# A change to a kernel

A Trainium2 kernel in Tile for eight cores. Each change is traced through the code before it is run; then its result is given, and at the end why.

## The inputs

From the reference program:

~~~python
D_MODEL = 1024
BATCH = 1
SEQ = 2048
DEPTH = 1
S5_WIDTH = D_MODEL
S5_GROUP = 16
S5_GROUPS = S5_WIDTH // S5_GROUP
S5_STATE = 64
SSD_HEAD_DIM = 64
SSD_WIDTH = D_MODEL
SSD_HEADS = SSD_WIDTH // SSD_HEAD_DIM
SSD_GROUPS = 2
SSD_STATE = 128
SSD_CONV = 4
SSD_CHUNK = 128
SSD_CONV_DIM = SSD_WIDTH + 2 * SSD_GROUPS * SSD_STATE
MIX_WIDTH = S5_WIDTH + SSD_WIDTH
IN_PROJ = S5_WIDTH + SSD_WIDTH + SSD_CONV_DIM + SSD_HEADS
IN_SPLITS = (S5_WIDTH, S5_WIDTH + SSD_WIDTH, S5_WIDTH + SSD_WIDTH + SSD_CONV_DIM)
FFN_HIDDEN = ((8 * D_MODEL + 3 * 256 - 1) // (3 * 256)) * 256
EPS = 1e-6
kernel_name = 'hybrid_s5_ssd_parallel_heads'
_first_inputs = setup_float32
_narrow_inputs = setup_float32
~~~

## The kernel

This version passes the check below.

~~~python
import functools
import math
import numpy as np
import concourse.bass as bass
from concourse import mybir
from concourse.libnrt import PhysicalAddress, get_dma_mask_from_physical, logical_to_physical_core_id
from concourse.kernels.custom_comms.operand import DstId, remote_transfer
from concourse.kernels.custom_comms.mesh import (
    tile_mesh_allgather_device,
    tile_mesh_alltoall_device,
)
ACT = mybir.ActivationFunctionType
ALU = mybir.AluOpType
F32 = mybir.dt.float32
BF = mybir.dt.bfloat16
ALL = ("core_a", "core_b", "hbm")
GROUPS = [list(range(8))]
EPS = 1e-6
TWO_PI = 2.0 * math.pi
C1 = 6.28125
C2 = TWO_PI - C1
MAGIC = 12582912.0
PI_F = 3.1415925
TURN = 6.283185
NB4 = 19
def input_shard_spec():
    g = (None, ALL, None)
    return {
        "s5_lam_re": g,
        "s5_lam_im": g,
        "s5_log_step": (None, ALL),
        "s5_b_re": (None, ALL, None, None),
        "s5_b_im": (None, ALL, None, None),
        "s5_c_re": (None, ALL, None, None),
        "s5_c_im": (None, ALL, None, None),
        "s5_d": (None, ALL),
    }
def kernel(tc, ins, outs):
    nc = tc.nc
    import ml_dtypes
    out = outs[0]
    V, S, G, T = nc.vector, nc.scalar, nc.gpsimd, nc.tensor
    ar = np.arange(128)
    ident_np = np.eye(128, dtype=np.float32)
    u_np = (ar[:, None] <= ar[None, :]).astype(np.float32)
    sl_np = (ar[:, None] > ar[None, :]).astype(np.float32)
    cbf = nc.inline_tensor(
        np.concatenate([ident_np, u_np, sl_np, np.ones((128, 128), np.float32)], axis=1).astype(ml_dtypes.bfloat16),
        name="const_bf",
    )
    kv = np.zeros((128, 17 + 16 + 128 + 66 + 66), np.float32)
    kv[:, 0:17] = np.arange(17)
    kv[:, 17:33] = 15 - np.arange(16)
    kv[:, 33:161] = np.arange(128)
    top = ar < 64
    o = 161
    for a, b, steps in ((0.25, 0.5, kv[0, 0:17]), (0.5, 0.75, kv[0, 0:17]), (0.25, 0.0, kv[0, 17:33]), (0.5, 0.25, kv[0, 17:33])):
        n = len(steps)
        kv[:, o : o + n] = steps
        kv[:, o + 66 : o + 66 + n] = np.where(top, a, b)[:, None]
        o += n
    cf = nc.inline_tensor(np.concatenate([kv, u_np, np.ones((128, 128), np.float32), sl_np], axis=1), name="const_f")
    NKV = kv.shape[1]
    pt = np.zeros((8, 16), np.float32)
    for r in range(8):
        pt[r, 0:8] = np.arange(8) < r
        pt[r, 8] = r > 0
    ptab = nc.inline_tensor(pt, name="pid_tab")
    pools = []
    order = tc.manual_schedule(engines={mybir.EngineType.PE, mybir.EngineType.Activation, mybir.EngineType.DVE, mybir.EngineType.Pool, mybir.EngineType.SP})
    order.__enter__()
    def sb(name, bufs=1):
        p = tc.sbuf_pool(name=name, bufs=bufs)
        pools.append(p)
        return p.__enter__()
    cst = sb("cst")
    wp = sb("wp", 6)
    act = sb("act")
    prm = sb("prm")
    ps = tc.psum_pool(name="ps", bufs=5)
    psp = ps.__enter__()
    pt_ = tc.psum_pool(name="pst", bufs=2)
    ptp = pt_.__enter__()
    pa_ = tc.psum_pool(name="psa", bufs=1)
    pap = pa_.__enter__()
    turn = [0, 0]
    def mm():
        turn[0] += 1
        return psp.tile([128, 512], F32, name="mm", tag=f"mm{turn[0] % 5}", bufs=1)
    def tp():
        turn[1] += 1
        return ptp.tile([128, 1024], BF, name="tp", tag=f"tp{turn[1] % 2}", bufs=1)
    def b4(name, shape=(128, 2, 1024), dt=BF):
        return act.tile(list(shape), dt, name=name, tag="b4", bufs=NB4)
    def c2(name, shape=(128, 1024), dt=BF):
        return act.tile(list(shape), dt, name=name, tag="c2", bufs=5)
    def k1(name):
        return act.tile([128, 256], F32, name=name, tag="k1", bufs=5)
    def take(gen, n):
        for _ in range(n):
            if next(gen, gen) is gen:
                return
    def drain(gen):
        for _ in gen:
            pass
    nhalf = cst.tile([128, 4], F32, name="nhalf")
    G.memset(nhalf[:], -0.5)
    ss = act.tile([128, 3], F32, name="ss")
    G.memset(ss[:], 0.0)
    warm = act.tile([128, 1], F32, name="warm")
    V.memset(warm[:], 0.0)
    hp = prm.tile([128, 1], F32, name="hp")
    V.memset(hp[:], math.pi / 2)
    S.activation(warm[:], warm[:], ACT.Exp)
    wz = act.tile([128, 512], BF, name="wz")
    V.memset(wz[:], 0.0)
    pz_ = mm()
    for _ in range(8):
        T.matmul(pz_[:], wz[:, 0:128], wz[:], start=True, stop=True)
    W3 = b4("W3", (128, 8, 256))
    V.memset(W3[:], 0.0)
    pid = nc.sync.partition_id()
    x = ins["x"]
    xr = b4("xr")
    for t in range(2):
        nc.sync.dma_start(out=xr[:, t, :], in_=x[0, bass.ds(pid * 256 + t * 128, 128), :])
    win = ins["w_in"][0].rearrange("(k p) n -> p k n", p=128)
    def wtile(src, cols, parts=1):
        t = wp.tile([128, 8, 512], BF, name="w")
        n = 8 // parts
        for i in range(parts):
            nc.sync.dma_start(out=t[:, i * n : i * n + n, 0:cols], in_=src[:, i * n : i * n + n, :])
        return t
    w_u = [wtile(win[:, :, 0:512], 512, 2)]
    xh = c2("xh", (3, 1024))
    nc.sync.dma_start(out=xh[:], in_=x[0, bass.ds((pid * 256 + 2045) % 2048, 3), :])
    ptb = cst.tile([128, 16], F32, name="ptb")
    nc.sync.dma_start(out=ptb[:], in_=ptab[bass.ds(pid, 1), :].to_broadcast([128, 16]))
    w_u.append(wtile(win[:, :, 512:1024], 512, 2))
    cfb = cst.tile([128, NKV + 384], F32, name="cfb")
    nc.gpsimd.dma_start(out=cfb[:, 0:NKV], in_=cf[:, 0:NKV])
    cb = cst.tile([128, 512], BF, name="cb")
    nc.scalar.dma_start(out=cb[:], in_=cbf[:, :])
    ident, umask, slow, ones = cb[:, 0:128], cb[:, 128:256], cb[:, 256:384], cb[:, 384:512]
    off = {"norm_mix": 0, "s5_lam_re": 8, "s5_lam_im": 16, "ssd_conv_w": 24, "ssd_conv_b": 72}
    offB = {"s5_norm": 0, "ssd_norm": 8, "norm_ffn": 16, "s5_b_glu": 24}
    vecN = act.tile([24, 128], BF, name="vecN")
    vecA = act.tile([60, 128], BF, name="vecA")
    vecB = act.tile([32, 128], BF, name="vecB")
    def rows(ap):
        return ap.rearrange("(r c) -> r c", c=128)
    nc.scalar.dma_start(out=vecN[0:8, :], in_=rows(ins["norm_mix"][0]))
    for nm in ("s5_lam_re", "s5_lam_im"):
        o = off[nm]
        nc.scalar.dma_start(out=vecN[o : o + 8, :].rearrange("r (d n) -> r d n", d=2), in_=ins[nm][0].unsqueeze(1).to_broadcast([8, 2, 64]))
    stb = prm.tile([128, 8], BF, name="stb")
    nc.gpsimd.dma_start(out=stb[:], in_=ins["s5_log_step"][:, :].to_broadcast([128, 8]))
    nc.gpsimd.dma_start(out=vecA[48:60, :], in_=rows(ins["ssd_conv_b"][0]))
    nc.gpsimd.dma_start(out=vecA[0:48, :], in_=rows(ins["ssd_conv_w"][0].rearrange("k c -> (k c)")))
    uf, onesf, slf = (cfb[:, NKV + 128 * i : NKV + 128 * i + 128] for i in range(3))
    rowb = cst.tile([1, 1568], BF, name="rowb")
    nc.gpsimd.dma_start(out=rowb[:, 1536:1552], in_=ins["ssd_dt_bias"][:, :])
    hb = cst.tile([128, 32], BF, name="hb")
    nc.gpsimd.dma_start(out=hb[:, 0:16], in_=ins["ssd_a_log"][:, :].to_broadcast([128, 16]))
    Bp = prm.tile([128, 2, 8, 16], BF, name="Bp")
    for i, nm in enumerate(("s5_b_re", "s5_b_im")):
        for d in range(2):
            nc.sync.dma_start(out=Bp[d * 64 : d * 64 + 64, i], in_=ins[nm][0].rearrange("g p h -> p g h"))
    Cn = prm.tile([128, 2, 128], BF, name="Cn")
    for i, nm in enumerate(("s5_c_re", "s5_c_im")):
        nc.sync.dma_start(out=Cn[:, i, :].rearrange("r (d n) -> r d n", d=2), in_=ins[nm][0].rearrange("g h p -> (g h) p").unsqueeze(1).to_broadcast([128, 2, 64]))
    wdt = cst.tile([128, 8, 16], BF, name="wdt")
    nc.sync.dma_start(out=wdt[:], in_=win[:, :, 3584:3600])
    w_x = [None] * 3
    for i in (2, 0):
        if i == 0:
            nc.sync.dma_start(out=cfb[:, NKV:], in_=cf[:, NKV:])
        w_x[i] = wtile(win[:, :, 2048 + i * 512 : 2048 + (i + 1) * 512], 512)
    dsk = prm.tile([16, 128], BF, name="dsk")
    nc.sync.dma_start(out=dsk[:], in_=ins["s5_d"][:, :].to_broadcast([16, 128]))
    nc.sync.dma_start(out=rowb[:, 0:1536], in_=ins["ssd_conv_b"][:, :])
    nc.sync.dma_start(out=hb[:, 16:32], in_=ins["ssd_d"][:, :].to_broadcast([128, 16]))
    gates = prm.tile([1, 8, 8], BF, name="gates")
    def gate(i, src):
        nc.sync.dma_start(out=gates[:, i, :], in_=src)
    junk = act.tile([128, 1024], BF, name="junk")
    step = prm.tile([128, 8], F32, name="step")
    for t in range(2):
        S.activation(junk[:], xr[:, t, :], ACT.Square, accum_out=ss[:, t : t + 1])
        if t == 0:
            S.activation(step[:], stb[:], ACT.Exp)
    rs = act.tile([128, 3], F32, name="rs")
    vt = cst.tile([128, 84], F32, name="vt")
    pv = tp()
    T.transpose(pv[:, 0:24], vecN[:], ident[0:24, 0:24])
    V.tensor_copy(out=vt[:, 0:24], in_=pv[:, 0:24])
    vt2 = cst.tile([128, 32], F32, name="vt2")
    def vcol(nm, i):
        return vt[:, off[nm] + i : off[nm] + i + 1] if nm in off else vt2[:, offB[nm] + i : offB[nm] + i + 1]
    xhn = c2("xhn", (3, 1024))
    xnT = b4("xnT", (128, 8, 260))
    xT = b4("xT", (128, 8, 256))
    xg = b4("xg", (128, 8, 256))
    rb = b4("rb", (128, 1024), F32)
    rsb = rb[:, 384:640]
    G.memset(rb[:, 0:128], 1.0)
    px = [tp(), tp()]
    for t in range(2):
        for k in range(8):
            o = (k % 4) * 256 + t * 128
            T.transpose(px[k // 4][:, o : o + 128], xr[:, t, k * 128 : (k + 1) * 128], ident)
    for _ in range(3):
        T.matmul(pz_[:], wz[:, 0:128], wz[:], start=True, stop=True)
    for k in range(4):
        V.tensor_scalar(xg[:, k, :], px[0][:, k * 256 : k * 256 + 256], vcol("norm_mix", k), None, ALU.mult)
        S.activation(xg[:, 4 + k, :], px[1][:, k * 256 : k * 256 + 256], ACT.Copy, scale=vcol("norm_mix", 4 + k))
    V.tensor_scalar(rs[:, 0:2], ss[:, 0:2], 1.0 / 1024, EPS, ALU.mult, ALU.add)
    G.tensor_tensor(rs[:, 0:2], rs[:, 0:2], nhalf[:, 0:2], ALU.pow)
    for i in range(2):
        V.tensor_copy(out=xT[:, i * 2 : i * 2 + 2, :].rearrange("p a b -> p (a b)"), in_=px[0][:, i * 512 : i * 512 + 512])
        S.copy(out=xT[:, 4 + i * 2 : 6 + i * 2, :].rearrange("p a b -> p (a b)"), in_=px[1][:, i * 512 : i * 512 + 512])
    for t in range(2):
        V.tensor_scalar(rb[:, 128 + t * 128 : 256 + t * 128], ident, rs[:, t : t + 1], None, ALU.mult)
    N = {}
    sph = c2("sph")
    cph = c2("cph")
    def s5_params():
        lr = vt[:, 8:16]
        li = vt[:, 16:24]
        e1 = prm.tile([128, 8], F32, name="e1")
        ang = prm.tile([128, 8], F32, name="ang")
        V.tensor_mul(ang[:], li, step[:])
        V.tensor_mul(e1[:], lr, step[:])
        mag = prm.tile([128, 8, 33], F32, name="mag")
        kvec = cfb[:, 0:33].unsqueeze(1).to_broadcast([128, 8, 33])
        V.tensor_tensor(mag[:], e1[:].unsqueeze(2).to_broadcast([128, 8, 33]), kvec, ALU.mult)
        yield
        S.activation(mag[:], mag[:], ACT.Exp)
        sm = prm.tile([128, 8], F32, name="sm")
        th = prm.tile([128, 8], F32, name="th")
        V.tensor_scalar(sm[:], ang[:], 1.0 / TWO_PI, MAGIC, ALU.mult, ALU.add)
        V.tensor_scalar(sm[:], sm[:], MAGIC, None, ALU.subtract)
        V.scalar_tensor_tensor(th[:], sm[:], -C1, ang[:], ALU.mult, ALU.add)
        yield
        V.scalar_tensor_tensor(th[:], sm[:], -C2, th[:], ALU.mult, ALU.add)
        V.tensor_scalar(th[:], th[:], PI_F, -PI_F, ALU.min, ALU.max)
        tht = prm.tile([128, 8], F32, name="tht")
        V.tensor_scalar(tht[:], th[:], 1.0 / TWO_PI, None, ALU.mult)
        args = prm.tile([128, 8, 66], F32, name="args")
        G.tensor_tensor(args[:], tht[:].unsqueeze(2).to_broadcast([128, 8, 66]), cfb[:, 161:227].unsqueeze(1).to_broadcast([128, 8, 66]), ALU.mult)
        G.tensor_tensor(args[:], args[:], cfb[:, 227:293].unsqueeze(1).to_broadcast([128, 8, 66]), ALU.add)
        yield
        t16 = prm.tile([128, 8], F32, name="t16")
        V.tensor_scalar(t16[:], tht[:], 16.0, None, ALU.mult)
        V.tensor_scalar(sm[:], t16[:], MAGIC, MAGIC, ALU.add, ALU.subtract)
        V.tensor_tensor(t16[:], t16[:], sm[:], ALU.subtract)
        phi = b4("phi", (128, 8, 128), F32)
        prn = b4("prn", (128, 1024), F32)
        pf = phi[:].rearrange("p g c -> p (g c)")
        G.tensor_tensor(phi[:], t16[:].unsqueeze(2).to_broadcast([128, 8, 128]), cfb[:, 33:161].unsqueeze(1).to_broadcast([128, 8, 128]), ALU.mult)
        yield
        af = args[:].rearrange("p a b -> p (a b)")
        rnd = b4("rnd", (128, 528), F32)
        V.tensor_scalar(rnd[:], af, MAGIC, MAGIC, ALU.add, ALU.subtract)
        V.tensor_tensor(af, af, rnd[:], ALU.subtract)
        sc = prm.tile([128, 16, 8], F32, name="sc")
        sn, cs, nr, q0 = (sc[:, i, :] for i in range(4))
        S.activation(warm[:], warm[:], ACT.Silu)
        S.activation(sn, th[:], ACT.Sin)
        S.activation(q0, th[:], ACT.Abs)
        S.activation(cs, q0, ACT.Sin, bias=hp[:], scale=-1.0)
        S.activation(af, af, ACT.Sin, scale=TURN)
        lam = vt[:, 8:24].rearrange("p (a g) -> p a g", a=2)
        den2, den, ee, pr, cc = (sc[:, 4:6, :], sc[:, 6, :], sc[:, 7:10, :], sc[:, 10:14, :], sc[:, 14:16, :])
        V.tensor_mul(den2, lam, lam)
        V.tensor_add(den, den2[:, 0], den2[:, 1])
        V.reciprocal(den, den)
        V.tensor_scalar(prn[:], pf, MAGIC, MAGIC, ALU.add, ALU.subtract)
        G.tensor_tensor(pf, pf, prn[:], ALU.subtract)
        yield
        m1 = mag[:, :, 1]
        V.tensor_tensor(nr, cs, m1, ALU.mult)
        V.tensor_tensor(ee[:, 1], sn, m1, ALU.mult)
        V.tensor_scalar(ee[:, 0:3:2], nr.unsqueeze(1).to_broadcast([128, 2, 8]), 1.0, None, ALU.subtract)
        V.tensor_tensor(pr[:, 0:2], ee[:, 0:2], lam, ALU.mult)
        V.tensor_tensor(pr[:, 2:4], ee[:, 1:3], lam, ALU.mult)
        V.tensor_tensor(cc[:, 0], pr[:, 0], pr[:, 1], ALU.add)
        V.tensor_tensor(cc[:, 1], pr[:, 2], pr[:, 3], ALU.subtract)
        V.tensor_tensor(cc, cc, den.unsqueeze(1).to_broadcast([128, 2, 8]), ALU.mult)
        yield
        S.activation(sph[:], pf, ACT.Sin, scale=TURN)
        S.activation(pf, pf, ACT.Abs)
        S.activation(cph[:], pf, ACT.Sin, bias=hp[:], scale=-TURN)
        yield
        PQ1 = args[:, :, 34:66]
        V.tensor_tensor(PQ1.rearrange("p g (a k) -> p g a k", a=2), PQ1.rearrange("p g (a k) -> p g a k", a=2), mag[:, :, 17:33].unsqueeze(2).to_broadcast([128, 8, 2, 16]), ALU.mult)
        H = prm.tile([128, 2, 8, 16], BF, name="H")
        hq = b4("hq", (128, 2, 8, 32), F32)
        for i in range(2):
            V.tensor_tensor(hq[:, i], PQ1, cc[:, i].unsqueeze(2).to_broadcast([128, 8, 32]), ALU.mult)
        V.tensor_tensor(H[:, 0], hq[:, 0, :, 0:16], hq[:, 1, :, 16:32], ALU.add)
        V.tensor_tensor(H[:, 1], hq[:, 0, :, 16:32], hq[:, 1, :, 0:16], ALU.subtract)
        yield
        PQ = prm.tile([128, 8, 34], BF, name="PQ")
        V.tensor_tensor(PQ[:].rearrange("p g (a k) -> p g a k", a=2), args[:, :, 0:34].rearrange("p g (a k) -> p g a k", a=2), mag[:, :, 0:17].unsqueeze(2).to_broadcast([128, 8, 2, 17]), ALU.mult)
        def cmul(dst, Xe, Ye, A, B, n, op, engs):
            t = b4("cm", (128, 8, n, 16))
            sh = [128, 8, n, 16]
            engs[0].tensor_tensor(dst[:], Xe.unsqueeze(3).to_broadcast(sh), A.unsqueeze(2).to_broadcast(sh), ALU.mult)
            engs[1].tensor_tensor(t[:], Ye.unsqueeze(3).to_broadcast(sh), B.unsqueeze(2).to_broadcast(sh), ALU.mult)
            yield
            V.tensor_tensor(dst[:], dst[:], t[:], op)
            yield
        W1t = N["W1t"] = b4("W1t", (128, 8, 16, 16))
        W2a = N["W2a"] = b4("W2a", (128, 8, 17, 16))
        W2b = N["W2b"] = b4("W2b", (128, 8, 16, 16))
        m16 = N["m16"] = b4("m16", (128, 8, 128), F32)
        Pe, Qe = PQ[:, :, 0:17], PQ[:, :, 17:34]
        N["w2a"] = cmul(W2a, Pe, Qe, Cp[:, 0], Cp[:, 1], 17, ALU.add, (G, G))
        N["w2b"] = cmul(W2b, Qe[:, :, 1:17], Pe[:, :, 1:17], Cp[:, 0], Cp[:, 1], 16, ALU.subtract, (G, V))
        yield from cmul(W1t, H[:, 0], H[:, 1], Bp[:, 0], Bp[:, 1], 16, ALU.add, (V, G))
        S.copy(m16[:], mag[:, :, 16:17].to_broadcast([128, 8, 128]))
        V.memset(m16[:, :, 0:1], 0.0)
        yield
    sp = s5_params()
    diag = act.tile([128, 12, 4, 128], BF, name="diag", tag="s16", bufs=2)
    wcv = vt[:, 24:72].rearrange("p (k j) -> p j k", j=12)
    def tap(j, eng=G):
        if eng is G:
            G.tensor_tensor(diag[:, j], ident.unsqueeze(1).to_broadcast([128, 4, 128]), wcv[:, j].unsqueeze(2).to_broadcast([128, 4, 128]), ALU.mult)
        else:
            for k in range(4):
                S.activation(diag[:, j, k], ident, ACT.Copy, scale=wcv[:, j, k : k + 1])
    uT = b4("uT", (128, 8, 256))
    pu = [mm() for _ in range(4)]
    def u_first(ks):
        for k in ks:
            for j in range(4):
                T.matmul(pu[j][:, 0:256], w_u[0][:, k, j * 128 : (j + 1) * 128], xg[:, k, :], start=k == 0, stop=k == 7)
    def normed(ks):
        for k in ks:
            V.scalar_tensor_tensor(xnT[:, k, 4:260], xT[:, k, :], vcol("norm_mix", k), rsb, ALU.mult, ALU.mult)
    u_first(range(4))
    pv = tp()
    T.transpose(pv[:, 0:60], vecA[:], ident[0:60, 0:60])
    u_first(range(4, 6))
    pr = pap.tile([128, 512], F32, name="acc")
    T.matmul(pr[:, 0:256], rb[:, 0:128], rb[:, 128:384], start=True, stop=True)
    u_first(range(6, 8))
    take(sp, 4)
    S.copy(rsb, pr[:, 0:256])
    S.copy(out=vt[:, 24:84], in_=pv[:, 0:60])
    S.activation(junk[0:3, :], xh[:], ACT.Square, accum_out=ss[0:3, 2:3])
    V.tensor_scalar(rs[0:3, 2:3], ss[0:3, 2:3], 1.0 / 1024, EPS, ALU.mult, ALU.add)
    G.tensor_tensor(rs[0:3, 2:3], rs[0:3, 2:3], nhalf[0:3, 0:1], ALU.pow)
    for j in (8, 9, 10):
        tap(j, S)
    for j in (11, 0, 1):
        tap(j)
    normed(range(1))
    def uevac(j, p):
        V.tensor_tensor(uT[:, j, :], p[:, 0:256], rsb, ALU.mult)
    for j in range(4):
        uevac(j, pu[j])
    V.tensor_scalar(xhn[:], xh[:], rs[0:3, 2:3], ptb[0:3, 8:9], ALU.mult, ALU.mult)
    normed(range(1, 8))
    for j in range(4, 8):
        p = mm()
        for k in range(8):
            T.matmul(p[:, 0:256], w_u[1][:, k, (j - 4) * 128 : (j - 3) * 128], xg[:, k, :], start=k == 0, stop=k == 7)
        uevac(j, p)
    uAll = b4("uAll", (128, 8, 256))
    tile_mesh_alltoall_device(tc, uAll[:], uT[:], replica_groups=GROUPS, stream="u")
    gate(0, uAll[0:1, 7, 0:8])
    w_x[1] = wtile(win[:, :, 2048 + 512 : 2048 + 1024], 512)
    w_z = [wtile(win[:, :, 1024 + i * 512 : 1024 + (i + 1) * 512], 512) for i in range(2)]
    for nm, o in offB.items():
        nc.sync.dma_start(out=vecB[o : o + 8, :], in_=rows(ins[nm][0]))
    gfin = cst.tile([128, 1024], BF, name="gfin")
    nc.sync.dma_start(out=gfin[:], in_=ins["norm_final"][:].unsqueeze(0).to_broadcast([128, 1024]))
    wglu = ins["s5_w_glu"][0].rearrange("(k p) n -> p k n", p=128)
    wout = ins["w_out"][0].rearrange("(k p) n -> p k n", p=128)
    w_g = [wtile(wglu[:, :, i * 512 : (i + 1) * 512], 512) for i in range(2)]
    w_ob = [wtile(wout[:, 8:16, i * 512 : (i + 1) * 512], 512) for i in range(2)]
    dtp = act.tile([128, 2, 16], F32, name="dtp")
    dta = act.tile([128, 3, 16], F32, name="dta")
    dtb = act.tile([128, 2, 16], BF, name="dtb")
    dhi = act.tile([128, 2, 16], BF, name="dhi")
    edec = act.tile([128, 112], F32, name="edec")
    wx = act.tile([128, 3, 16], BF, name="wx")
    et0 = act.tile([128, 16], BF, name="et0")
    U16 = mybir.dt.uint16
    PAY = 144
    snd = c2("snd", (128, 8, PAY), U16)
    rcv = c2("rcv", (128, 8, PAY), U16)
    seg = [b4("seg", (128, 16, 128)) for _ in range(2)]
    def decays():
        S.activation(dtp[:].rearrange("p a b -> p (a b)"), pd[:, 0:32], ACT.Softplus)
        ahb = act.tile([128, 16], F32, name="ahb")
        S.activation(ahb[:], hb[:, 0:16], ACT.Exp)
        yield
        for t in range(2):
            V.scalar_tensor_tensor(dta[:, t, :], dtp[:, t, :], -1.0, ahb[:], ALU.mult, ALU.mult)
        V.tensor_copy(out=dhi[:], in_=dta[:, 0:2, :])
        V.tensor_copy(out=dta[:, 2, :], in_=dta[:, 0, :])
        V.tensor_copy(out=dtb[:], in_=dtp[:])
        for c in range(2):
            V.tensor_tensor(seg[c][:], umask.unsqueeze(1).to_broadcast([128, 16, 128]), dhi[:, c, :].unsqueeze(2).to_broadcast([128, 16, 128]), ALU.mult)
        yield
        pc = pap.tile([128, 512], F32, name="acc")
        df = dta[:].rearrange("p a b -> p (a b)")
        T.matmul(pc[:, 0:32], uf, df[:, 0:32], start=True, stop=True, skip_group_check=True)
        T.matmul(pc[:, 64:112], slf, df, start=True, stop=False, skip_group_check=True)
        T.matmul(pc[:, 64:80], onesf, df[:, 16:32], start=False, stop=True, skip_group_check=True)
        T.matmul(pc[:, 32:64], onesf, df[:, 0:32], start=True, stop=True, skip_group_check=True)
        S.activation(edec[:], pc[:, 0:112], ACT.Exp)
        V.tensor_mul(edec[:, 48:64], edec[:, 48:64], edec[:, 32:48])
        V.tensor_mul(wx[:, 0:2, :].rearrange("p a b -> p (a b)"), edec[:, 64:96], dtp[:].rearrange("p a b -> p (a b)"))
        V.tensor_mul(wx[:, 2, :], edec[:, 96:112], dtp[:, 0, :])
        V.tensor_copy(out=et0[:], in_=edec[:, 32:48])
        V.tensor_copy(
            out=snd[:, :, 128:PAY].bitcast(F32).rearrange("p (g s) h -> p g s h", g=2),
            in_=edec[:, 48:64].rearrange("p (g h) -> p g h", g=2).unsqueeze(2).to_broadcast([128, 2, 4, 8]),
        )
        yield
    L = [b4("L", (128, 16, 128)) for _ in range(2)]
    def seg_exp():
        for c in range(2):
            for q in range(4):
                p = mm()
                T.matmul(p[:], slow, seg[c][:, q * 4 : q * 4 + 4, :].rearrange("p a b -> p (a b)"), start=True, stop=True)
                S.activation(L[c][:, q * 4 : q * 4 + 4, :].rearrange("p a b -> p (a b)"), p[:], ACT.Exp)
                yield
    p = tp()
    for k in range(8):
        T.transpose(p[:, k * 4 : k * 4 + 3], xhn[:, k * 128 : (k + 1) * 128], ident[0:3, 0:3])
    V.tensor_tensor(xnT[:, :, 1:4], p[:, 0:32].rearrange("p (k c) -> p k c", c=4)[:, :, 0:3], vt[:, 0:8].unsqueeze(2).to_broadcast([128, 8, 3]), ALU.mult)
    take(sp, 2)
    pd = pap.tile([128, 512], F32, name="acc")
    for t in range(2):
        T.matmul(pd[:, t * 16 : t * 16 + 16], ones[0:1, :], rowb[:, 1536:1552], start=t == 0, stop=False, skip_group_check=True)
        for k in range(8):
            T.matmul(pd[:, t * 16 : t * 16 + 16], xnT[:, k, 4 + t * 128 : 132 + t * 128], wdt[:, k, :], start=False, stop=k == 7, skip_group_check=True)
    dc = decays()
    xbc = act.tile([128, 12, 260], BF, name="xbc", tag="b6", bufs=1)
    uc = b4("uc", (128, 8, 16, 16))
    uv = uAll[:].rearrange("p r (c s) -> p s (r c)", s=16)
    U = b4("U", (128, 2, 8, 128))
    def s5_in():
        for q in range(2):
            p = tp()
            for s in range(8):
                T.transpose(p[:, s * 128 : s * 128 + 128], uv[:, q * 8 + s, :], ident)
            V.tensor_copy(out=uc[:, :, q * 8 : q * 8 + 8, :].rearrange("p g s h -> p s g h"), in_=p[:].rearrange("p (s g h) -> p s g h", s=8, g=8))
            yield
        for hf in range(2):
            p = tp()
            for g in range(8):
                T.transpose(p[:, g * 128 : g * 128 + 128], uc[:, g, hf * 8 : hf * 8 + 8, :].rearrange("p s h -> p (s h)"), ident)
            S.copy(U[:, hf].rearrange("p g c -> p (g c)"), p[:])
            yield
    Cp = prm.tile([128, 2, 8, 16], BF, name="Cp")
    W1a = b4("W1a", (128, 2, 8, 128))
    W1b = b4("W1b", (128, 2, 8, 128))
    def w1_t():
        W1t = N["W1t"]
        for hf in range(2):
            p = tp()
            for g in range(8):
                T.transpose(p[:, g * 128 : g * 128 + 128], W1t[:, g, hf * 8 : hf * 8 + 8, :].rearrange("p s h -> p (s h)"), ident)
            pv2 = p[:].rearrange("p (g r) -> p g r", r=128)
            S.copy(W1a[:, hf], pv2)
            V.tensor_copy(out=W1b[:, hf, :, 0:64], in_=pv2[:, :, 64:128])
            S.mul(W1b[:, hf, :, 64:128], pv2[:, :, 0:64], -1.0)
            yield
    wt = w1_t()
    si = s5_in()
    sx = seg_exp()
    for n, j in enumerate((8, 9, 10, 11, 0, 1, 2, 3, 4, 5, 6, 7)):
        p = mm()
        for k in range(8):
            T.matmul(p[:, 0:259], w_x[j // 4][:, k, (j % 4) * 128 : (j % 4 + 1) * 128], xnT[:, k, 1:260], start=k == 0, stop=k == 7)
        if n == 0:
            p2 = tp()
            for i in range(2):
                T.transpose(p2[:, i * 128 : i * 128 + 128], Cn[:, i, :], ident)
            V.tensor_copy(out=Cp[:].rearrange("p a g h -> p (a g h)"), in_=p2[:, 0:256])
        S.copy(out=xbc[:, j, 0:259], in_=p[:, 0:259])
        if n == 0:
            take(sp, 2)
            for t in (2, 3):
                tap(t, S)
        if n in (0, 8):
            take(dc, 1)
        if n in (4, 5, 7, 8):
            take(si, 1)
        if n == 5:
            drain(sp)
            take(dc, 1)
            w2a, w2b = N["w2a"], N["w2b"]
            take(w2a, 1)
            for t in (4, 5, 6, 7):
                tap(t)
            take(w2b, 1)
        if n in (9, 10):
            take(wt, 1)
    W1t, W2a, W2b, m16 = (N[i] for i in ("W1t", "W2a", "W2b", "m16"))
    BC = c2("BC", (128, 4, 256))
    def conv_bc():
        for j in range(4):
            p = mm()
            for k in range(4):
                T.matmul(p[:, 0:256], diag[:, 8 + j, k, :], xbc[:, 8 + j, k : k + 256], start=k == 0, stop=k == 3)
            S.activation(BC[:, j, :], p[:, 0:256], ACT.Silu, bias=vcol("ssd_conv_b", 8 + j))
            yield
    wst = b4("wst", (128, 1024), F32)
    tmp = b4("tmp", (128, 1024), F32)
    pcs = b4("pcs", (128, 2, 8, 128))
    G.memset(pcs[:, :, :, 0:1], 0.0)
    def s5_states(q):
        cols = slice(q * 512, q * 512 + 512)
        pa, pb = mm(), mm()
        for w, pp in ((W1a, pa), (W1b, pb)):
            for g4 in range(4):
                g = q * 4 + g4
                for hf in range(2):
                    T.matmul(pp[:, g4 * 128 : g4 * 128 + 128], w[:, hf, g, :], U[:, hf, g, :], start=hf == 0, stop=hf == 1, skip_group_check=True)
        V.tensor_tensor(wst[:, cols], pa[:], cph[:, cols], ALU.mult)
        V.tensor_tensor(tmp[:, cols], pb[:], sph[:, cols], ALU.mult)
        V.tensor_tensor(wst[:, cols], wst[:, cols], tmp[:, cols], ALU.add)
        V.tensor_tensor_scan(wst[:, cols], m16[:].rearrange("p g c -> p (g c)")[:, cols], wst[:, cols], 0.0, ALU.mult, ALU.add)
    def s5_rotate(q):
        cols = slice(q * 512, q * 512 + 512)
        w3 = wst[:, cols].rearrange("p (g c) -> p g c", c=128)
        for i, tb in enumerate((cph, sph)):
            V.tensor_tensor(pcs[:, i, q * 4 : q * 4 + 4, 1:128], w3[:, :, 0:127], tb[:, cols].rearrange("p (g c) -> p g c", c=128)[:, :, 0:127], ALU.mult)
    def hsplit(ap):
        return ap.rearrange("q (h p) -> q p h", p=64)
    def hv(ap):
        return ap.rearrange("q (g p h) -> q g p h", g=2, h=8)
    def hbc(ap):
        return ap.rearrange("q (g h) -> q g h", g=2).unsqueeze(2).to_broadcast([128, 2, 64, 8])
    def ph(ap):
        return ap.rearrange("q (p h) -> q p h", h=8)
    xs = b4("xs")
    def conv_x():
        for c in range(2):
            for h in range(2):
                p = mm()
                T.matmul(p[:], ones[0:1, :], rowb[:, h * 512 : h * 512 + 512], start=True, stop=False, skip_group_check=True)
                for i in range(4):
                    for k in range(4):
                        T.matmul(
                            p[:, i * 128 : (i + 1) * 128],
                            xbc[:, h * 4 + i, c * 128 + k : c * 128 + k + 128],
                            diag[:, h * 4 + i, k, :],
                            start=False,
                            stop=(i == 3 and k == 3),
                            skip_group_check=True,
                        )
                S.activation(ph(xs[:, c, h * 512 : h * 512 + 512]), hsplit(p[:]), ACT.Silu)
                yield
    dskd = prm.tile([16, 8, 16], F32, name="dskd")
    V.tensor_tensor(dskd[:], dsk[:].rearrange("p (g h) -> p g h", h=16), ident[0:16, 0:16].unsqueeze(1).to_broadcast([16, 8, 16]), ALU.mult)
    Kt = b4("Kt", (16, 8, 256))
    zs = b4("zs")
    def zproj():
        for t in range(2):
            for h in range(2):
                p = mm()
                for k in range(8):
                    T.matmul(p[:], xnT[:, k, 4 + t * 128 : 132 + t * 128], w_z[h][:, k, :], start=k == 0, stop=k == 7)
                S.activation(zs[:, t, h * 512 : h * 512 + 512], p[:], ACT.Silu)
                yield
    zp = zproj()
    CBm = act.tile([128, 4, 128], BF, name="CBm")
    t1 = b4("t1")
    pcb = []
    def cb_mm():
        for c in range(2):
            p = tp()
            p = p[:].bitcast(F32)
            for g in range(2):
                T.matmul(p[:, g * 128 : g * 128 + 128], BC[:, g, c * 128 : c * 128 + 128], BC[:, 2 + g, c * 128 : c * 128 + 128], start=True, stop=True, skip_group_check=True)
            pcb.append(p)
    def cb_masked():
        for c in range(2):
            V.tensor_tensor(CBm[:, c * 2 : c * 2 + 2, :], pcb[c][:, 0:256].rearrange("p (g l) -> p g l", g=2), umask.unsqueeze(1).to_broadcast([128, 2, 128]), ALU.mult)
    def l_masked(c):
        for q in range(4):
            lq = L[c][:, q * 4 : q * 4 + 4, :]
            V.tensor_tensor(lq, lq, CBm[:, c * 2 + q // 2, :].unsqueeze(1).to_broadcast([128, 4, 128]), ALU.mult)
    def ssd_in():
        for c in range(2):
            for g in range(2):
                p = mm()
                for h in range(8):
                    T.matmul(p[:, h * 64 : h * 64 + 64], L[c][:, g * 8 + h, :], ph(xdt[:, c, g * 512 : g * 512 + 512])[:, :, h], start=True, stop=True, skip_group_check=True)
                V.tensor_tensor(hsplit(t1[:, c, g * 512 : g * 512 + 512]), hsplit(p[:]), ph(xsD[:, c, g * 512 : g * 512 + 512]), ALU.add)
            yield
    cx, cbc, w2a, w2b, zp, sd = conv_x(), conv_bc(), N["w2a"], N["w2b"], zproj(), ssd_in()
    drain(sx)
    S.activation(warm[:], warm[:], ACT.Silu)
    s5_states(0)
    drain(cbc)
    take(cx, 2)
    xw = b4("xw")
    xw2 = c2("xw2")
    xsD = b4("xsD")
    def weighted(c, g):
        cs_ = slice(g * 512, g * 512 + 512)
        V.tensor_tensor(ph(xw[:, c, cs_]), ph(xs[:, c, cs_]), wx[:, c, g * 8 : g * 8 + 8].unsqueeze(1).to_broadcast([128, 64, 8]), ALU.mult)
    def skipped(c):
        G.tensor_tensor(hv(xsD[:, c, :]), hv(xs[:, c, :]), hbc(hb[:, 16:32]), ALU.mult)
    drain(w2a)
    drain(w2b)
    weighted(0, 0)
    for gp in range(4):
        p = mm()
        for g2 in range(2):
            g = gp * 2 + g2
            T.matmul(p[0:16, g2 * 256 : g2 * 256 + 256], W1t[:, g, 15, :], W2a[:, g, 0:16, :].rearrange("p t h -> p (t h)"), start=True, stop=True, skip_group_check=True)
        pk = p[0:16, :].rearrange("p (g k) -> p g k", k=256)
        gs2 = slice(gp * 2, gp * 2 + 2)
        V.tensor_tensor(Kt[:, gs2, 0:16], pk[:, :, 0:16], dskd[:, gs2, :], ALU.add)
        S.copy(out=Kt[:, gs2, 16:256], in_=pk[:, :, 16:256])
    for s in range(8):
        nc.sync.dma_start(out=W3[s * 16 : s * 16 + 16, :, s * 16 : 256], in_=Kt[:, :, 0 : 256 - 16 * s])
    weighted(0, 1)
    s5_states(1)
    skipped(0)
    G.tensor_tensor(hv(xw2[:]), hv(xs[:, 0, :]), hbc(wx[:, 2, :]), ALU.mult)
    take(cx, 2)
    weighted(1, 0)
    s5_rotate(0)
    weighted(1, 1)
    s5_rotate(1)
    Brm = act.tile([128, 2, 256], BF, name="Brm")
    p = tp()
    for c in range(2):
        for g in range(2):
            T.transpose(p[:, (c * 2 + g) * 128 : (c * 2 + g + 1) * 128], BC[:, g, c * 128 : c * 128 + 128], ident)
    S.copy(Brm[:].rearrange("p a b -> p (a b)"), p[:, 0:512])
    take(zp, 1)
    cb_mm()
    for g in range(2):
        p = mm()
        for c in range(2):
            T.matmul(p[:], Brm[:, c, g * 128 : g * 128 + 128], xw[:, c, g * 512 : g * 512 + 512], start=c == 0, stop=c == 1)
        S.copy(snd[:, g * 4 : g * 4 + 4, 0:128].bitcast(BF), p[:].rearrange("p (s f) -> p s f", s=4))
    tile_mesh_alltoall_device(tc, rcv[:], snd[:], replica_groups=GROUPS, stream="s")
    skipped(1)
    cb_masked()
    xdt = b4("xdt")
    for c in range(2):
        V.tensor_tensor(hv(xdt[:, c, :]), hv(xs[:, c, :]), hbc(dtb[:, c, :]), ALU.mult)
    l_masked(0)
    l_masked(1)
    take(zp, 1)
    pvo = b4("pvo", (128, 8, 128))
    G.memset(pvo[:, 0, :], 0.0)
    G.tensor_copy(out=pvo[:, 1, :], in_=rcv[:, 0, 0:128].bitcast(BF))
    ef = b4("ef", (128, 7, 128), F32)
    for r in range(1, 7):
        e_in = ef[:, r - 1, :] if r > 1 else rcv[:, 0, 0:128].bitcast(BF)
        e_out = ef[:, r, :]
        V.tensor_tensor(e_out.rearrange("q (p h) -> q p h", h=8), e_in.rearrange("q (p h) -> q p h", h=8), rcv[:, r, 128:PAY].bitcast(F32).unsqueeze(1).to_broadcast([128, 16, 8]), ALU.mult)
        V.tensor_tensor(e_out, e_out, rcv[:, r, 0:128].bitcast(BF), ALU.add)
        G.tensor_copy(out=pvo[:, r + 1, :], in_=e_out)
    prev = b4("prev")
    tile_mesh_alltoall_device(tc, prev[:, 0, :].rearrange("p (s f) -> p s f", s=8), pvo[:], replica_groups=GROUPS, stream="s")
    gate(1, prev[0:1, 0, 0:8])
    w_oa = [wtile(wout[:, 0:8, i * 512 : (i + 1) * 512], 512) for i in range(2)]
    gs = b4("gs", (128, 16, 8, 16))
    gT = b4("gT", (128, 128, 16))
    gA = b4("gA", (128, 8, 256))
    for gp in range(4):
        p = mm()
        for g2 in range(2):
            g = gp * 2 + g2
            o = p[:, g2 * 256 : g2 * 256 + 256]
            T.matmul(o, pcs[:, 0, g, :], W2a[:, g, 1:17, :].rearrange("p t h -> p (t h)"), start=True, stop=False, skip_group_check=True)
            T.matmul(o, pcs[:, 1, g, :], W2b[:, g].rearrange("p t h -> p (t h)"), start=False, stop=False, skip_group_check=True)
            T.matmul(o, U[:, 0, g, :], W3[:, g, :], start=False, stop=False, skip_group_check=True)
            T.matmul(o[:, 128:256], U[:, 1, g, :], W3[:, g, 0:128], start=False, stop=True, skip_group_check=True)
        S.activation(
            gs[:, :, gp * 2 : gp * 2 + 2, :].rearrange("p t g h -> p g t h"),
            p[:].rearrange("p (g t h) -> p g t h", g=2, t=16),
            ACT.Gelu_apprx_tanh,
        )
    take(sd, 1)
    for q in range(2):
        p = tp()
        for t in range(8):
            T.transpose(p[:, t * 128 : t * 128 + 128], gs[:, q * 8 + t].rearrange("p g h -> p (g h)"), ident)
        S.copy(out=gT[:, :, q * 8 : q * 8 + 8].rearrange("p c t -> p t c"), in_=p[:].rearrange("p (t c) -> p t c", t=8))
    tile_mesh_alltoall_device(tc, gA[:], gT[:].rearrange("p (s c) t -> p s (c t)", s=8), replica_groups=GROUPS, stream="g")
    S0 = c2("S0")
    for g in range(2):
        p = mm()
        T.matmul(p[:], Brm[:, 0, g * 128 : g * 128 + 128], xw2[:, g * 512 : g * 512 + 512], start=True, stop=True)
        S.copy(S0[:, g * 512 : g * 512 + 512], p[:])
    drain(sd)
    pv = tp()
    T.transpose(pv[:, 0:32], vecB[:], ident[0:32, 0:32])
    V.tensor_copy(out=vt2[:], in_=pv[:, 0:32])
    hbg = act.tile([128, 8], F32, name="hbg")
    V.tensor_scalar(hbg[:], vt2[:, 24:32], 0.5, None, ALU.mult)
    take(zp, 1)
    V.tensor_tensor(hv(prev[:, 1, :]), hv(prev[:, 0, :]), hbc(et0[:]), ALU.mult)
    V.tensor_tensor(prev[:, 1, :], prev[:, 1, :], S0[:], ALU.add)
    yb = b4("yb")
    sy = act.tile([128, 2], F32, name="sy")
    def yoff(c):
        for g in range(2):
            cs_ = slice(g * 512, g * 512 + 512)
            p = mm()
            T.matmul(p[:], BC[:, 2 + g, c * 128 : c * 128 + 128], prev[:, c, cs_], start=True, stop=True)
            ev = edec[:, c * 16 + g * 8 : c * 16 + g * 8 + 8].unsqueeze(1).to_broadcast([128, 64, 8])
            V.tensor_tensor(hsplit(yb[:, c, cs_]), ph(p[:]), ev, ALU.mult)
        V.tensor_tensor(yb[:, c, :], yb[:, c, :], t1[:, c, :], ALU.add)
        V.tensor_tensor(yb[:, c, :], yb[:, c, :], zs[:, c, :], ALU.mult)
    ya = b4("ya", (128, 8, 256))
    sg = b4("sg", (128, 8, 256))
    qs = act.tile([128, 256], F32, name="qs")
    qsb = act.tile([128, 2, 256], BF, name="qsb")
    def summed(n, i, t):
        if n:
            G.tensor_tensor(qs[:] if n < 7 else qsb[:, i, :], qs[:], t, ALU.add)
    def glu(n):
        p = mm()
        for k in range(8):
            T.matmul(p[:, 0:256], w_g[n // 4][:, k, (n % 4) * 128 : (n % 4 + 1) * 128], gA[:, k, :], start=k == 0, stop=k == 7)
        S.activation(sg[:, n, :], p[:, 0:256], ACT.Tanh, bias=hbg[:, n : n + 1], scale=0.5)
        yield
        V.scalar_tensor_tensor(sg[:, n, :], sg[:, n, :], 1.0, gA[:, n, :], ALU.add, ALU.mult)
        V.tensor_scalar(ya[:, n, :], sg[:, n, :], vcol("s5_norm", n), None, ALU.mult)
        t_ = k1("qt") if n else qs
        G.tensor_tensor(t_[:], sg[:, n, :], sg[:, n, :], ALU.mult)
        summed(n, 0, t_[:])
        yield
    gl = [glu(n) for n in range(8)]
    yoff(0)
    drain(zp)
    yoff(1)
    def yb_norm(c):
        V.tensor_scalar(sy[:, c : c + 1], sy[:, c : c + 1], 1.0 / 1024, EPS, ALU.mult, ALU.add)
        G.tensor_tensor(sy[:, c : c + 1], sy[:, c : c + 1], nhalf[:, 0:1], ALU.pow)
        V.tensor_scalar(yb[:, c, :], yb[:, c, :], sy[:, c : c + 1], None, ALU.mult)
    S.activation(junk[:], yb[:, 0, :], ACT.Square, accum_out=sy[:, 0:1])
    take(gl[0], 1)
    take(gl[1], 1)
    S.activation(junk[:], yb[:, 1, :], ACT.Square, accum_out=sy[:, 1:2])
    yb_norm(0)
    take(gl[2], 1)
    take(gl[0], 1)
    yb_norm(1)
    take(gl[3], 1)
    take(gl[1], 1)
    take(gl[4], 1)
    take(gl[2], 1)
    take(gl[3], 1)
    take(gl[5], 1)
    ybT = b4("ybT", (128, 8, 256))
    for hf in range(2):
        p = tp()
        for kk in range(4):
            k = hf * 4 + kk
            for c in range(2):
                T.transpose(p[:, kk * 256 + c * 128 : kk * 256 + c * 128 + 128], yb[:, c, k * 128 : k * 128 + 128], ident)
        for kk in range(4):
            k = hf * 4 + kk
            if hf:
                V.tensor_scalar(ybT[:, k, :], p[:, kk * 256 : kk * 256 + 256], vcol("ssd_norm", k), None, ALU.mult)
            else:
                S.activation(ybT[:, k, :], p[:, kk * 256 : kk * 256 + 256], ACT.Copy, scale=vcol("ssd_norm", k))
    take(gl[6], 1)
    take(gl[7], 1)
    for n in range(4, 8):
        take(gl[n], 1)
    eps = act.tile([128, 2], F32, name="eps")
    V.memset(eps[:, 0:1], EPS)
    V.memset(eps[:, 1:2], 4.0 * EPS)
    def rstd_of(i, dst, e):
        pz = pap.tile([128, 512], F32, name="acc")
        T.matmul(pz[:, 0:256], ones, qsb[:, i, :], start=True, stop=True)
        S.activation(dst, pz[:, 0:256], ACT.Abs_reciprocal_sqrt, bias=eps[:, e : e + 1], scale=1.0 / 1024)
    xa = b4("xa", (128, 8, 256))
    def out_ssd(n):
        wc = slice((n % 4) * 128, (n % 4 + 1) * 128)
        p = mm()
        for i, k in enumerate((0, 4, 1, 5, 2, 6, 3, 7)):
            T.matmul(p[:, 0:256], w_ob[n // 4][:, k, wc], ybT[:, k, :], start=i == 0, stop=i == 7)
        V.tensor_tensor(xa[:, n, :], p[:, 0:256], xT[:, n, :], ALU.add)
    for n in range(8):
        out_ssd(n)
        if n == 5:
            S.activation(warm[:], warm[:], ACT.Abs_reciprocal_sqrt, bias=eps[:, 0:1])
    ra = k1("ra")
    rstd_of(0, ra[:], 1)
    x1 = b4("x1", (128, 8, 256))
    hU = b4("hU", (128, 8, 256))
    hT = b4("hT", (128, 8, 256))
    for n in range(8):
        wc = slice((n % 4) * 128, (n % 4 + 1) * 128)
        p = mm()
        for k in range(8):
            T.matmul(p[:, 0:256], w_oa[n // 4][:, k, wc], ya[:, k, :], start=k == 0, stop=k == 7)
        t_ = k1("xt")
        V.tensor_tensor(t_[:], p[:, 0:256], ra[:], ALU.mult)
        V.tensor_tensor(x1[:, n, :], t_[:], xa[:, n, :], ALU.add)
        V.tensor_scalar(hU[:, n, :], x1[:, n, :], vcol("norm_ffn", n), None, ALU.mult)
        t2 = k1("qt") if n else qs
        S.activation(t2[:], x1[:, n, :], ACT.Square)
        summed(n, 1, t2[:])
    rf = k1("rf")
    RAW = 5
    wgate = ins["w_gate"][0].rearrange("(k p) n -> p k n", p=128)
    wup = ins["w_up"][0].rearrange("(k p) n -> p k n", p=128)
    wdown = ins["w_down"][0].rearrange("(k p) n -> p k n", p=128)
    ff = act.tile([128, 22, 256], BF, name="ff", tag="s16", bufs=2)
    wd = []
    def load_down():
        a = len(wd)
        if a < 11:
            t = b4("wd")
            nc.sync.dma_start(out=t[:], in_=wdown[:, a * 2 : a * 2 + 2, :])
            wd.append(t)
    def gated(j, p, p2):
        gt = act.tile([128, 256], BF, name="gt", bufs=3)
        if j < RAW:
            gf = k1("gf")
            V.tensor_tensor(gf[:], p[:, 0:256], rf[:], ALU.mult)
            S.activation(gt[:], gf[:], ACT.Silu)
            gu = k1("gu")
            V.tensor_tensor(gu[:], p2[:, 0:256], rf[:], ALU.mult)
            V.tensor_tensor(ff[:, j, :], gu[:], gt[:], ALU.mult)
            if j < 4:
                for n in range(2 * j, 2 * j + 2):
                    V.tensor_tensor(hT[:, n, :], hU[:, n, :], rf[:], ALU.mult)
        else:
            S.activation(gt[:], p[:, 0:256], ACT.Silu)
            V.tensor_tensor(ff[:, j, :], p2[:, 0:256], gt[:], ALU.mult)
    for b in range(6):
        n4 = 4 if b < 5 else 2
        wg = wtile(wgate[:, :, b * 512 : b * 512 + n4 * 128], n4 * 128)
        wu = wtile(wup[:, :, b * 512 : b * 512 + n4 * 128], n4 * 128)
        if b >= 2:
            load_down()
            load_down()
            load_down()
        for i in range(n4):
            j = b * 4 + i
            h_ = hU if j < RAW else hT
            p, p2 = mm(), mm()
            for ks in ((range(8),) if j else (range(7), (7,))):
                for p_, w_ in ((p, wg), (p2, wu)):
                    for k in ks:
                        T.matmul(p_[:, 0:256], w_[:, k, i * 128 : i * 128 + 128], h_[:, k, :], start=k == 0, stop=k == 7)
                    if j == 1 and p_ is p:
                        rstd_of(1, rf[:], 0)
                        first()
            if j:
                gated(j, p, p2)
            else:
                first = functools.partial(gated, j, p, p2)
    fin = b4("fin")
    WAVES = ((1,), (2, 4), (5, 6), (3,), (7,))
    ev = [[wp.tile([128, 2, 1024], BF, name="w") for _ in WAVES] for _ in range(2)]
    def collect(t, src, ev):
        with tc.collective(replica_groups=GROUPS, shared_outs=[e[:] for e in ev], sems=len(WAVES), stream=("out", t)) as cc:
            recv = cc.sems
            for arm in tc.SwitchCoreId([mybir.EngineType.Pool, mybir.EngineType.SP], n=256):
                first = arm.logical - arm.logical % 8
                phys = [logical_to_physical_core_id(first + r, arm.node_id_4, trn_type="TRN2") for r in range(8)]
                masks = [get_dma_mask_from_physical(p, phys[0]) for p in phys]
                me = arm.logical % 8
                to = PhysicalAddress.from_phys(phys[0])
                if me:
                    mine = next(q for q, w in enumerate(WAVES) if me in w)
                    cc.remote_dma_fused(
                        [
                            remote_transfer(
                                dst_ids=[DstId(rid=to.rid, pnc=to.pnc)],
                                dma_engine_mask=masks[me],
                                remote_sem=recv[mine].sem,
                                src=src,
                                dst=ev[mine][:, WAVES[mine].index(me), :],
                            )
                        ]
                    )
                else:
                    o = out[0].rearrange("(r t p) d -> t p r d", r=8, t=2)[t]
                    nc.sync.dma_start(out=o[:, 0, :], in_=src)
                    cc.wait_entry_barrier(synchronizes=[])
                    for q, w in enumerate(WAVES):
                        a, b, n = w[0], w[-1], len(w)
                        cc.wait_inc(recv[q], sum(bin(masks[r]).count("1") for r in w), acquire=[ev[q][:]])
                        nc.sync.dma_start(out=o[:, a : b + 1 : max(1, b - a), :], in_=ev[q][:, 0:n, :])
    S.activation(warm[:], warm[:], ACT.Abs_reciprocal_sqrt, bias=eps[:, 0:1])
    sf = act.tile([128, 2], F32, name="sf")
    sfh = act.tile([128, 2, 2], F32, name="sfh")
    for t in range(2):
        pp = [mm(), mm()]
        fg = b4("fg", (128, 512), F32)
        for h in range(2):
            for i in range(4):
                T.matmul(pp[h][:, i * 128 : i * 128 + 128], x1[:, h * 4 + i, t * 128 : t * 128 + 128], ident, start=i == 0, stop=False, skip_group_check=True)
            for j in range(22):
                T.matmul(pp[h][:], ff[:, j, t * 128 : t * 128 + 128], wd[j // 2][:, j % 2, h * 512 : h * 512 + 512], start=False, stop=j == 21, skip_group_check=True)
            S.activation(junk[:, 0:512], pp[h][:], ACT.Square, accum_out=sfh[:, t, h : h + 1])
            if h == 0:
                V.tensor_tensor(fg[:], pp[0][:], gfin[:, 0:512], ALU.mult)
                V.tensor_scalar(sfh[:, t, 0:1], sfh[:, t, 0:1], 1.0 / 1024, EPS, ALU.mult, ALU.add)
        S.activation(sf[:, t : t + 1], sfh[:, t, 1:2], ACT.Abs_reciprocal_sqrt, bias=sfh[:, t, 0:1], scale=1.0 / 1024)
        S.activation(fin[:, t, 0:512], fg[:], ACT.Copy, scale=sf[:, t : t + 1])
        V.scalar_tensor_tensor(fin[:, t, 512:1024], pp[1][:], sf[:, t : t + 1], gfin[:, 512:1024], ALU.mult, ALU.mult)
        collect(t, fin[:, t, :], ev[t])
    order.__exit__(None, None, None)
    pa_.__exit__(None, None, None)
    pt_.__exit__(None, None, None)
    ps.__exit__(None, None, None)
    for p in reversed(pools):
        p.__exit__(None, None, None)
~~~

## The check

Each version is built for the chip and then run in the instruction-level simulator with its race detector on. The run must end, and the outputs must be finite and agree with the reference within bounds. A version can fail by a data race, a semaphore race, a deadlock, NaN or inf, wrong values, a read of memory that it has not written, or a refusal by the build. The simulator fills memory that was never written with NaN and refuses most reads of bytes that still belong to an earlier tile. Tile gives a tile its slot at its first write; tiles of one tag take their slots in the order in which the code first writes them, while other ready work may be reordered; a deadlock over slots is found when the kernel is built.

## Change 1, to the kernel above

~~~diff
--- before.py
+++ after.py
@@ -362,17 +362,15 @@
         V.tensor_tensor(uT[:, j, :], p[:, 0:256], rsb, ALU.mult)
     for j in range(4):
         uevac(j, pu[j])
+    normed(range(1, 5))
     V.tensor_scalar(xhn[:], xh[:], rs[0:3, 2:3], ptb[0:3, 8:9], ALU.mult, ALU.mult)
-    normed(range(1, 8))
+    normed(range(5, 8))
     for j in range(4, 8):
         p = mm()
         for k in range(8):
             T.matmul(p[:, 0:256], w_u[1][:, k, (j - 4) * 128 : (j - 3) * 128], xg[:, k, :], start=k == 0, stop=k == 7)
-        uevac(j, p)
+        pu.append(p)
     uAll = b4("uAll", (128, 8, 256))
-    tile_mesh_alltoall_device(tc, uAll[:], uT[:], replica_groups=GROUPS, stream="u")
-    gate(0, uAll[0:1, 7, 0:8])
-    w_x[1] = wtile(win[:, :, 2048 + 512 : 2048 + 1024], 512)
     w_z = [wtile(win[:, :, 1024 + i * 512 : 1024 + (i + 1) * 512], 512) for i in range(2)]
     for nm, o in offB.items():
         nc.sync.dma_start(out=vecB[o : o + 8, :], in_=rows(ins[nm][0]))
@@ -435,6 +433,11 @@
     for k in range(8):
         T.transpose(p[:, k * 4 : k * 4 + 3], xhn[:, k * 128 : (k + 1) * 128], ident[0:3, 0:3])
     V.tensor_tensor(xnT[:, :, 1:4], p[:, 0:32].rearrange("p (k c) -> p k c", c=4)[:, :, 0:3], vt[:, 0:8].unsqueeze(2).to_broadcast([128, 8, 3]), ALU.mult)
+    for j in range(4, 8):
+        uevac(j, pu[j])
+    tile_mesh_alltoall_device(tc, uAll[:], uT[:], replica_groups=GROUPS, stream="u")
+    gate(0, uAll[0:1, 7, 0:8])
+    w_x[1] = wtile(win[:, :, 2048 + 512 : 2048 + 1024], 512)
     take(sp, 2)
     pd = pap.tile([128, 512], F32, name="acc")
     for t in range(2):
@@ -457,7 +460,7 @@
             p = tp()
             for g in range(8):
                 T.transpose(p[:, g * 128 : g * 128 + 128], uc[:, g, hf * 8 : hf * 8 + 8, :].rearrange("p s h -> p (s h)"), ident)
-            S.copy(U[:, hf].rearrange("p g c -> p (g c)"), p[:])
+            (V.tensor_copy if hf else S.copy)(out=U[:, hf].rearrange("p g c -> p (g c)"), in_=p[:])
             yield
     Cp = prm.tile([128, 2, 8, 16], BF, name="Cp")
     W1a = b4("W1a", (128, 2, 8, 128))
@@ -469,7 +472,7 @@
             for g in range(8):
                 T.transpose(p[:, g * 128 : g * 128 + 128], W1t[:, g, hf * 8 : hf * 8 + 8, :].rearrange("p s h -> p (s h)"), ident)
             pv2 = p[:].rearrange("p (g r) -> p g r", r=128)
-            S.copy(W1a[:, hf], pv2)
+            (V.tensor_copy if hf else S.copy)(out=W1a[:, hf], in_=pv2)
             V.tensor_copy(out=W1b[:, hf, :, 0:64], in_=pv2[:, :, 64:128])
             S.mul(W1b[:, hf, :, 64:128], pv2[:, :, 0:64], -1.0)
             yield
@@ -485,11 +488,9 @@
             for i in range(2):
                 T.transpose(p2[:, i * 128 : i * 128 + 128], Cn[:, i, :], ident)
             V.tensor_copy(out=Cp[:].rearrange("p a g h -> p (a g h)"), in_=p2[:, 0:256])
-        S.copy(out=xbc[:, j, 0:259], in_=p[:, 0:259])
+        (V.tensor_copy if n < 6 else S.copy)(out=xbc[:, j, 0:259], in_=p[:, 0:259])
         if n == 0:
             take(sp, 2)
-            for t in (2, 3):
-                tap(t, S)
         if n in (0, 8):
             take(dc, 1)
         if n in (4, 5, 7, 8):
@@ -502,7 +503,9 @@
             for t in (4, 5, 6, 7):
                 tap(t)
             take(w2b, 1)
-        if n in (9, 10):
+        if n in (6, 7):
+            tap(n - 4, S)
+        if n in (8, 9):
             take(wt, 1)
     W1t, W2a, W2b, m16 = (N[i] for i in ("W1t", "W2a", "W2b", "m16"))
     BC = c2("BC", (128, 4, 256))
@@ -814,7 +817,7 @@
         S.activation(t2[:], x1[:, n, :], ACT.Square)
         summed(n, 1, t2[:])
     rf = k1("rf")
-    RAW = 5
+    RAW = 6
     wgate = ins["w_gate"][0].rearrange("(k p) n -> p k n", p=128)
     wup = ins["w_up"][0].rearrange("(k p) n -> p k n", p=128)
     wdown = ins["w_down"][0].rearrange("(k p) n -> p k n", p=128)
~~~

### Trace

1. The diff by hunk.
   - Hunk 1: `normed(range(1, 8))` is split around the `xhn` scaling. The evacuations of u columns 4 to 7 become `pu.append(p)` (PSUM tags mm*). The `uAll` all-to-all, `gate(0, ...)` and the load of `w_x[1]` (pool `wp`, tag "w", 6 slots) leave this place.
   - Hunk 2: those four evacuations, the all-to-all, the gate and the `w_x[1]` load reappear after the halo write `xnT[:, :, 1:4]`.
   - Hunks 3 and 4: the second half of the `U` and `W1a` copies moves from ScalarE to VectorE.
   - Hunk 5: six of the `xbc` copies go to VectorE, and `tap(2)`, `tap(3)` leave n == 0.
   - Hunk 6: those taps run at n = 6, 7, and `take(wt, 1)` runs at n = 8, 9.
   - Hunk 7: `RAW = 6`.

2. Hunk 1, `normed`. The indices 0, then 1 to 4, then 5 to 7 still cover 0 to 7 once each. `rsb` is written earlier by `S.copy(rsb, pr[:, 0:256])`. The `xhn` scaling reads `rs[0:3, 2:3]`, which the pow on GpSimd wrote before it. All eight columns of `xnT` have a writer before the first reader. Closed.

3. Hunks 1 and 2, PSUM. Are any of the four banks kept open in `pu` reused before evacuation? `pz_` is turn 1, tag mm1. `pu[0..3]` are turns 2 to 5, tags mm2, mm3, mm4, mm0. `pu[4..7]` are turns 6 to 9, tags mm1, mm2, mm3, mm4. The first matmul into mm1 follows the last `pz_` matmul on PE, and those into mm2 to mm4 need the evacuations of `pu[0..2]`, which are still written above. The next `mm()` is turn 10 in the conv loop, tag mm0, and turn 11 on mm1 comes after the moved `uevac(4, ...)`. `seg_exp` is a generator that is first advanced at `drain(sx)`, so it takes no bank in between. The halo transposes use `tp()`, another pool. No bank is overtaken.

4. Hunk 2, who writes `uT` before the all-to-all. Columns 0 to 3 are evacuated at the old place and 4 to 7 just before `tile_mesh_alltoall_device`. The b4 first writes between the old and new places are none: `w_z`, `w_g` and `w_ob` use `wp`, and `take(sp, 2)` still follows. The b4 order of first writes is therefore unchanged there. The reader `uv` is first used at n = 4 through `si`. Closed.

5. Hunk 2, the "w" tag. Where does the `w_x[1]` load now stand among the first writes of that tag? Every `wtile` call makes one tile and writes it by `nc.sync.dma_start`, with `wp = sb("wp", 6)`. In the passing code the order is: 1 w_u0, 2 w_u1, 3 w_x2, 4 w_x0, 5 w_x1, 6 w_z0, 7 w_z1, 8 w_g0, 9 w_g1, 10 w_ob0, 11 w_ob1. After the change the lines `w_z = [...]`, `w_g = [...]` and `w_ob = [...]` stay where they were, while `w_x[1] = wtile(...)` stands below them. The order is: 1 w_u0, 2 w_u1, 3 w_x2, 4 w_x0, 5 w_z0, 6 w_z1, 7 w_g0, 8 w_g1, 9 w_ob0, 10 w_ob1, 11 w_x1.

6. Slots by hand for that order.
   - Tiles 1 to 6 fill the six slots.
   - Tiles 7 and 8 need w_u0 and w_u1 to be released; their last readers are the u matmuls, which come before the conv loop on PE.
   - Tile 9, w_ob0, needs a third release. w_x2 is read at n = 0 to 3 (`w_x[j // 4]` with j = 8, 9, 10, 11).
   - Tile 10, w_ob1, needs a fourth release. w_x0 is read at n = 4 to 7 (j = 0 to 3).
   - Tile 11, w_x1, needs a fifth release. The holders are then w_z0, w_z1, w_g0, w_g1, w_ob0 and w_ob1, six tiles in six slots.

7. Can any of the six be released before w_x1 is needed? w_x1 is read at n = 8 to 11 (j = 4 to 7), in `T.matmul(p[:, 0:259], w_x[j // 4][:, k, ...], ...)`. The w_z tiles are read only inside `zproj`, whose generator is first advanced by `take(zp, 1)` after the `Brm` transposes, far below the conv loop. The w_g tiles are read in `glu`, and the w_ob tiles in `out_ssd`, later still. No reader of any holder stands before n = 8.

8. Could reordering bring `zproj` ahead of n = 8? The kernel enters `tc.manual_schedule` naming PE, Activation, DVE, Pool and SP, so the written order governs those engines. The Trainium skill's page on PSUM states that matmuls start and complete in program order. Another ordering of ready work does not help the dependency either. The `zproj` generator that `take(zp, 1)` advances is written after the conv loop, and its z matmuls share the rotating mm banks with the conv matmuls: turn 18 (n = 8) onwards must be written and drained before later turns of those tags get their slots.

9. The cycle is then: PE at n = 8 waits for the w_x1 DMA; that DMA waits for one of the six holders to be released; the earliest release, w_z0, waits for z matmuls that stand behind n = 8 on PE. A first conjecture could be that only the SP queue is delayed by w_ob0 and w_ob1 waiting for n = 3 and n = 7. That delay would clear, but the wait of tile 11 does not.

10. The gate and all-to-all. `gate(0, ...)` now queues behind the w_ob loads on SP, which wait until n = 7, while `si` is first taken at n = 4. The `si` transposes need `uAll`, hence the exchange. Whether the exchange itself issues from SP is not in the printed lines, so nothing is rested on it.

11. Hunks 3 and 4. `V.tensor_copy` from a bf16 transpose in PSUM to SBUF is a read, and the PSUM page of the Trainium skill allows VectorE reads of any dtype. The outputs `U` and `W1a` lie in SBUF. Legal.

12. Hunks 5 and 6. The VectorE copy of fp32 PSUM to bf16 `xbc` is legal. `diag[:, 2]` and `diag[:, 3]` are written at n = 6 and 7 by ScalarE; their readers are in `conv_x`, first taken after the loop. `wt` reads `W1t`, complete after `drain(sp)` at n = 5, so n = 8, 9 have their input. Both takes still happen.

13. Hunk 7. With `RAW = 6`, j = 5 uses `hU` and multiplies by `rf`; `hT` is filled at j = 0 to 3, before its first reader j = 6. Two more k1 tiles, `gf` and `gu`, rotate through five slots with readers close behind. The algebra of j = 5 is unchanged.

14. Weighing: the PSUM, write-before-read and operand checks close. The eleventh tile of tag "w" cannot get a slot on any schedule, because all six holders are freed only by work behind its own readers. The forecast is a slot deadlock, expected to be reported while the kernel is built.

Verdict before the run: it deadlocks (chance of passing: 3 in 100).

### Result

The version deadlocked.

~~~text
concourse.bass_interp.DeadlockException: Deadlock detected!
Tile w_439 (needed by I-440, InstDMACopy from kernel.py::132) is waiting for a slot of tag 'w' (without tag= or offset=, a tile's tag is its name) of pool 'wp' (bufs=6); all of that tag's slots are held by w_386, w_388, w_396, w_398, w_400, w_402.
If the tiles on a line above must be live at the same time, raise bufs= for their tag or give some of them another tag.
Core 0, ins I-653, InstMatmult from kernel.py::485 deadlocked waiting for instruction I-440, InstDMACopy from kernel.py::132 to complete in instruction I-653
Core 0, ins I-654, InstMatmult from kernel.py::485 deadlocked waiting for instruction I-440, InstDMACopy from kernel.py::132 to complete in instruction I-654
Core 0, ins I-654, InstMatmult from kernel.py::485 deadlocked waiting for instruction I-653, InstMatmult from kernel.py::485 to start in instruction I-654
Core 0, ins I-655, InstMatmult from kernel.py::485 deadlocked waiting for instruction I-654, InstMatmult from kernel.py::485 to start in instruction I-655
Core 0, ins I-658, InstMatmult from kernel.py::485 deadlocked waiting for instruction I-440, InstDMACopy from concourse/ker
~~~

## Trying a fix

Steps 5 to 9 found this fault. Tile w_439 is the eleventh, w_x1; its load I-440 from line 132 finds the six slots held by w_386 to w_402, which are w_z, w_g and w_ob. The matmuls of line 485 from I-653 read it. The cut last line adds nothing.

~~~diff
--- before.py
+++ after.py
@@ -372,4 +372,5 @@
         pu.append(p)
     uAll = b4("uAll", (128, 8, 256))
+    w_x[1] = wtile(win[:, :, 2048 + 512 : 2048 + 1024], 512)
     w_z = [wtile(win[:, :, 1024 + i * 512 : 1024 + (i + 1) * 512], 512) for i in range(2)]
     for nm, o in offB.items():
@@ -379,6 +380,4 @@
     wglu = ins["s5_w_glu"][0].rearrange("(k p) n -> p k n", p=128)
     wout = ins["w_out"][0].rearrange("(k p) n -> p k n", p=128)
-    w_g = [wtile(wglu[:, :, i * 512 : (i + 1) * 512], 512) for i in range(2)]
-    w_ob = [wtile(wout[:, 8:16, i * 512 : (i + 1) * 512], 512) for i in range(2)]
     dtp = act.tile([128, 2, 16], F32, name="dtp")
     dta = act.tile([128, 3, 16], F32, name="dta")
@@ -438,5 +437,6 @@
     tile_mesh_alltoall_device(tc, uAll[:], uT[:], replica_groups=GROUPS, stream="u")
     gate(0, uAll[0:1, 7, 0:8])
-    w_x[1] = wtile(win[:, :, 2048 + 512 : 2048 + 1024], 512)
+    w_g = [wtile(wglu[:, :, i * 512 : (i + 1) * 512], 512) for i in range(2)]
+    w_ob = [wtile(wout[:, 8:16, i * 512 : (i + 1) * 512], 512) for i in range(2)]
     take(sp, 2)
     pd = pap.tile([128, 512], F32, name="acc")
~~~

The w_x1 load is again fifth of its tag and takes a free slot. w_g1, w_ob0 and w_ob1 wait for w_x2, w_x0 and w_x1, whose readers end at n = 3, 7 and 11. These loads now stand behind the exchange and gate(0), so SP cannot hold uAll, needed at n = 4, behind them. The order of the tag matches the passing kernel. The remaining risk is a hidden fault in the moved evacuations or copies. Chance of passing: 86 in 100.

The patched version passed the check.

The run confirms that the patched version completes within bounds; it was not run on a chip. The patch cures the slot cycle. It gives up the change's placing of `w_x[1]` behind the exchange, and of `w_g` and `w_ob` ahead of it. Moving those two behind `gate(0, ...)` rests on the chance that the exchange waits in SP's order behind them, a guess at left-out lines. The first run's message speaks against it: w_402 is w_ob1, and it already holds the slot that the readers of w_x0 free at n = 7. On PE these stand behind the `si` transposes of n = 4, which need `uAll`. No run tested that move alone, so its need is not proven.

## Why change 1 failed

Tiles of one tag take slots in the order of their first writes, as the check states. A tile's load must therefore find a slot whose earlier holder can be released without work that waits on that load. In the kernel before the change, `w_x[1]` was the fifth tile of six slots and waited for no release. The later tiles waited only for readers that did not wait on those tiles' own loads.

On a chip. The build stops while the instructions are being ordered, so no program exists and nothing reaches a chip.

The trace in hindsight. The forecast was right and so was the cause. Steps 5 to 7 decided it, by recounting the tag's first writes and finding no reader of a holder before n = 8; step 9 closes the cycle.

Step 10 left the exchange's queue open; the slot that w_ob1 holds in the message shows that the exchange was not held behind the `w_ob` loads. The patched version keeps the changes of steps 11 to 13.

To carry over. When a load is moved among others of one rotating tag, list the tag's first writes in the new order. Check for each tile that finds no free slot that some holder's last reader can run without waiting for that tile's load or for work queued behind it.
